# A change to a kernel

A Trainium2 kernel in Tile. Each change is traced through the code before it is run; then its result is given, and at the end why.

## The reference

~~~python
import jax, jax.numpy as jnp
from jax import lax
import numpy as np
D_MODEL = 1024
BATCH = 1
SEQ = 1024
DEPTH = 1
HEAD_DIM = 64
A_HEADS = 8
A_Q_RANK = 256
A_V_LATENT = 128
IDX_HEADS = 8
IDX_DIM = 64
B_HEADS = 8
D_FF = 2816
MAX_TOPK = 256
Q_BLOCK = 128
ROPE_THETA = 10000.0
EPS = 1e-6
A_WIDTH = A_HEADS * HEAD_DIM
B_WIDTH = B_HEADS * HEAD_DIM
IN_SPLITS = (A_Q_RANK, HEAD_DIM, A_V_LATENT, IDX_DIM, IDX_HEADS,
             B_WIDTH, B_WIDTH, B_WIDTH, D_MODEL, D_MODEL)
IN_COLS = sum(IN_SPLITS)
kernel_name = 'hybrid_dsa_stickbreak_macaron'
def rms_norm(x, g):
    xf = x.astype(jnp.float32)
    y = xf * lax.rsqrt(jnp.mean(xf * xf, axis=-1, keepdims=True) + EPS)
    return (y * g.astype(jnp.float32)).astype(x.dtype)
def swiglu(h, w_gate, w_up, w_down):
    return (jax.nn.silu(h @ w_gate) * (h @ w_up)) @ w_down
def rope_tables(positions, dim):
    inv_freq = ROPE_THETA ** (-jnp.arange(0, dim, 2, dtype=jnp.float32) / dim)
    ang = positions.astype(jnp.float32)[..., None] * inv_freq
    return jnp.cos(ang), jnp.sin(ang)
def apply_rope(x, cos, sin):
    xf = x.astype(jnp.float32)
    x1, x2 = jnp.split(xf, 2, axis=-1)
    return jnp.concatenate([x1 * cos - x2 * sin, x1 * sin + x2 * cos], axis=-1).astype(x.dtype)
def dsa_attention(q_a, k_a, v_a, q_idx, k_idx, w_idx, w_uv, top_k):
    bsz, seq = k_a.shape[0], k_a.shape[1]
    n_blocks = seq // Q_BLOCK
    key_pos = jnp.arange(seq)
    def block(i):
        q0 = i * Q_BLOCK
        qa = lax.dynamic_slice_in_dim(q_a, q0, Q_BLOCK, axis=1)
        qi = lax.dynamic_slice_in_dim(q_idx, q0, Q_BLOCK, axis=1)
        wi = lax.dynamic_slice_in_dim(w_idx, q0, Q_BLOCK, axis=1)
        t_pos = q0 + jnp.arange(Q_BLOCK)
        dots = jnp.einsum('bthd,bsd->bths', qi.astype(jnp.float32), k_idx.astype(jnp.float32))
        score = jnp.einsum('bths,bth->bts', jax.nn.relu(dots), wi.astype(jnp.float32))
        causal = key_pos[None, :] <= t_pos[:, None]
        score = jnp.where(causal[None], score, -jnp.inf)
        _, idx = lax.top_k(score, top_k)
        valid = idx <= t_pos[None, :, None]
        flat = idx.reshape(bsz, Q_BLOCK * top_k)[:, :, None]
        kg = jnp.take_along_axis(k_a, flat, axis=1).reshape(bsz, Q_BLOCK, top_k, HEAD_DIM)
        vg = jnp.take_along_axis(v_a, flat, axis=1).reshape(bsz, Q_BLOCK, top_k, A_V_LATENT)
        logits = jnp.einsum('bthd,btkd->bthk', qa.astype(jnp.float32), kg.astype(jnp.float32)) * (HEAD_DIM ** -0.5)
        logits = jnp.where(valid[:, :, None, :], logits, -jnp.inf)
        p = jax.nn.softmax(logits, axis=-1).astype(v_a.dtype)
        o_lat = jnp.einsum('bthk,btkc->bthc', p, vg)
        o = jnp.einsum('bthc,hcd->bthd', o_lat, w_uv)
        return o.reshape(bsz, Q_BLOCK, A_WIDTH)
    out = lax.map(block, jnp.arange(n_blocks))
    return out.transpose(1, 0, 2, 3).reshape(bsz, seq, A_WIDTH)
def stick_breaking_attention(q_b, k_b, v_b):
    bsz, seq = q_b.shape[0], q_b.shape[1]
    n_blocks = seq // Q_BLOCK
    key_pos = jnp.arange(seq)
    def block(i):
        q0 = i * Q_BLOCK
        qb = lax.dynamic_slice_in_dim(q_b, q0, Q_BLOCK, axis=1)
        t_pos = q0 + jnp.arange(Q_BLOCK)
        z = jnp.einsum('bthd,bshd->bhts', qb.astype(jnp.float32), k_b.astype(jnp.float32)) * (HEAD_DIM ** -0.5)
        strict = (key_pos[None, :] < t_pos[:, None])[None, None]
        log_not = jnp.where(strict, jax.nn.log_sigmoid(-z), 0.0)
        between = lax.cumsum(log_not, axis=3, reverse=True) - log_not
        log_a = jax.nn.log_sigmoid(z) + between
        a = jnp.where(strict, jnp.exp(log_a), 0.0).astype(v_b.dtype)
        o = jnp.einsum('bhts,bshd->bthd', a, v_b)
        return o.reshape(bsz, Q_BLOCK, B_WIDTH)
    out = lax.map(block, jnp.arange(n_blocks))
    return out.transpose(1, 0, 2, 3).reshape(bsz, seq, B_WIDTH)
def setup_inputs(seed: int = 0) -> dict:
    key = jax.random.key(seed)
    ks = jax.random.split(key, 24)
    f32 = jnp.float32
    def w(k, shape, fan_in):
        return jax.random.normal(k, shape, f32) * (fan_in ** -0.5)
    def gain(k, shape):
        return 1.0 + 0.02 * jax.random.normal(k, shape, f32)
    L = DEPTH
    return {
        'x': jax.random.normal(ks[0], (BATCH, SEQ, D_MODEL), f32),
        'positions': jnp.broadcast_to(jnp.arange(SEQ, dtype=jnp.int32), (BATCH, SEQ)),
        'g_ffn1': gain(ks[1], (L, D_MODEL)),
        'w1_gate': w(ks[2], (L, D_MODEL, D_FF), D_MODEL),
        'w1_up': w(ks[3], (L, D_MODEL, D_FF), D_MODEL),
        'w1_down': w(ks[4], (L, D_FF, D_MODEL), D_FF),
        'g_mix': gain(ks[5], (L, D_MODEL)),
        'w_in': w(ks[6], (L, D_MODEL, IN_COLS), D_MODEL),
        'g_cq': gain(ks[7], (L, A_Q_RANK)),
        'w_uq_a': w(ks[8], (L, A_Q_RANK, A_WIDTH), A_Q_RANK),
        'w_q_idx': w(ks[9], (L, A_Q_RANK, IDX_HEADS * IDX_DIM), A_Q_RANK),
        'g_q_a': gain(ks[10], (L, HEAD_DIM)),
        'g_k_a': gain(ks[11], (L, HEAD_DIM)),
        'w_uv_a': w(ks[12], (L, A_HEADS, A_V_LATENT, HEAD_DIM), A_V_LATENT),
        'w_o_a': w(ks[13], (L, A_WIDTH, D_MODEL), A_WIDTH),
        'w_o_b': w(ks[14], (L, B_WIDTH, D_MODEL), B_WIDTH),
        'w_out': w(ks[15], (L, D_MODEL, D_MODEL), D_MODEL),
        'g_ffn2': gain(ks[16], (L, D_MODEL)),
        'w2_gate': w(ks[17], (L, D_MODEL, D_FF), D_MODEL),
        'w2_up': w(ks[18], (L, D_MODEL, D_FF), D_MODEL),
        'w2_down': w(ks[19], (L, D_FF, D_MODEL), D_FF),
    }
def reference(x, positions, g_ffn1, w1_gate, w1_up, w1_down, g_mix, w_in, g_cq, w_uq_a, w_q_idx,
              g_q_a, g_k_a, w_uv_a, w_o_a, w_o_b, w_out, g_ffn2, w2_gate, w2_up, w2_down):
    bsz, seq, _ = x.shape
    top_k = min(MAX_TOPK, seq // 4)
    cos, sin = rope_tables(positions, HEAD_DIM)
    cos_h, sin_h = cos[:, :, None, :], sin[:, :, None, :]
    offsets = [int(o) for o in np.cumsum(IN_SPLITS)[:-1]]
    for l in range(DEPTH):
        x = x + 0.5 * swiglu(rms_norm(x, g_ffn1[l]), w1_gate[l], w1_up[l], w1_down[l])
        h = rms_norm(x, g_mix[l])
        proj = h @ w_in[l]
        (c_q, k_a, v_a, k_idx, w_idx, q_b, k_b, v_b, gate_a, gate_b) = jnp.split(proj, offsets, axis=-1)
        c_q = rms_norm(c_q, g_cq[l])
        q_a = (c_q @ w_uq_a[l]).reshape(bsz, seq, A_HEADS, HEAD_DIM)
        q_a = apply_rope(rms_norm(q_a, g_q_a[l]), cos_h, sin_h)
        k_a = apply_rope(rms_norm(k_a, g_k_a[l]), cos, sin)
        q_idx = apply_rope((c_q @ w_q_idx[l]).reshape(bsz, seq, IDX_HEADS, IDX_DIM), cos_h, sin_h)
        k_idx = apply_rope(k_idx, cos, sin)
        w_idx = w_idx * ((IDX_HEADS ** -0.5) * (IDX_DIM ** -0.5))
        y_a = dsa_attention(q_a, k_a, v_a, q_idx, k_idx, w_idx, w_uv_a[l], top_k)
        y_b = stick_breaking_attention(q_b.reshape(bsz, seq, B_HEADS, HEAD_DIM),
                                       k_b.reshape(bsz, seq, B_HEADS, HEAD_DIM),
                                       v_b.reshape(bsz, seq, B_HEADS, HEAD_DIM))
        merged = jax.nn.sigmoid(gate_a) * (y_a @ w_o_a[l]) + jax.nn.sigmoid(gate_b) * (y_b @ w_o_b[l])
        x = x + merged @ w_out[l]
        x = x + 0.5 * swiglu(rms_norm(x, g_ffn2[l]), w2_gate[l], w2_up[l], w2_down[l])
    return x
_drawn_inputs = setup_inputs
def setup_inputs(seed=0):
    import zlib
    import numpy as np
    out = dict(_drawn_inputs(seed))
    spreads = {}
    factors = {'g_ffn1': 5.455, 'g_mix': 5.095, 'g_cq': 8.0, 'g_q_a': 8.0, 'g_k_a': 8.0, 'g_ffn2': 7.616}
    for name, (base, spread) in spreads.items():
        noise = np.random.default_rng([zlib.crc32(name.encode()), seed]).standard_normal(out[name].shape)
        drawn = base * np.exp(spread * noise) if base else spread * noise
        out[name] = __import__('jax').numpy.asarray(drawn.astype(out[name].dtype))
    for name, factor in factors.items():
        out[name] = (out[name] * factor).astype(out[name].dtype)
    return out
~~~

## The kernel

This version passes the check below. Parts that the changes do not touch are left out, as marked.

~~~python
from contextlib import ExitStack
import concourse.bass as bass
import concourse.tile as tile
from concourse import mybir
from concourse._compat import with_exitstack
from concourse.masks import make_identity
F32 = mybir.dt.float32
F32R = mybir.dt.float32r
I32 = mybir.dt.int32
BF16 = mybir.dt.bfloat16
F16 = mybir.dt.float16
AF = mybir.ActivationFunctionType
ALU = mybir.AluOpType
AX = mybir.AxisListType
PSUM = bass.MemoryType.PSUM
DRAM = bass.MemoryType.DRAM
P = 128
S = 1024
D = 1024
NT = S // P
ND = D // P
DFF = 2816
NF = DFF // P
H = 8
HD = 64
QR = 256
VL = 128
TOPK = 256
EPS = 1e-6
NEG = -1e30
LOW = -3e38
C_CQ, C_KA, C_QB, C_KB, C_VB, C_GA, C_GB = 0, 256, 520, 1032, 1544, 2056, 3080
PI = 3.141592653589793
TWO_PI = 6.283185307179586
def _pieces(value, quantum_bits):
    out, rest = [], value
    for q in quantum_bits:
        c = round(rest * 2.0 ** q) / 2.0 ** q
        out.append(c)
        rest -= c
    out.append(rest)
    return out
def f32(ap):
    return ap.bitcast(F32)
def bc(ap, axis, n):
    a = ap.unsqueeze(axis)
    shape = list(a.shape)
    shape[axis] = n
    return a.to_broadcast(shape)
@with_exitstack
def trunk(ctx, tc, x, positions, g_ffn1, w1_gate, w1_up, w1_down, g_mix, w_in, g_cq, w_uq_a, w_q_idx,
# ... lines 52 to 54 left out
    cst = ctx.enter_context(tc.tile_pool(name="cst", bufs=1))
    small = ctx.enter_context(tc.tile_pool(name="small", bufs=4))
    dram = ctx.enter_context(tc.tile_pool(name="dram", bufs=1, space=DRAM))
    outer = ctx.enter_context(tc.tile_pool(name="outer", bufs=1))
    def rawt(name, shape=(P, 1024), dt=F32):
        return outer.tile(list(shape), dt, tag="raw", name=name, bufs=2)
    def wt(name):
        return outer.tile([P, 1024], F32R, tag="w", name=name, bufs=4)
    def ht(name, dt=F32R):
        return outer.tile([P, 1024], dt, tag="h", name=name, bufs=16)
    def early(n=6000):
        return tc.high_priority(offset=n)
    def sm(name, n=1, dt=F32):
        return small.tile([P, n], dt, name=name)
    ident = cst.tile([P, P], F32, name="ident")
    make_identity(nc, ident)
    mhalf = cst.tile([P, H], F32, name="mhalf")
    nc.vector.memset(mhalf, -0.5)
    def column(g, n, name):
        t = cst.tile([P, n], F32, name=name)
        nc.sync.dma_start(t, g[0].rearrange("(k p) -> p k", p=P))
        return t
# ... lines 77 to 80 left out
    def rsqrt(ss, n, dim):
        ms = sm("ms", n)
        nc.vector.tensor_scalar(ms, ss, 1.0 / dim, EPS, op0=ALU.mult, op1=ALU.add)
        rs = sm("rs", n)
        nc.gpsimd.tensor_tensor(rs, ms, mhalf[:, 0:n], op=ALU.pow)
        return rs
    def split(src, nm, view=None, rawt=rawt, wt=wt):
        raw = rawt(nm + "r")
        rv, n = (raw, 1024) if view is None else view(raw)
        nc.sync.dma_start(rv, src)
        wh = wt(nm + "h")
        nc.scalar.activation(wh[:, 0:n], raw[:, 0:n], AF.Copy)
        wl = wt(nm + "l")
        nc.gpsimd.tensor_tensor(wl[:, 0:n], raw[:, 0:n], f32(wh[:, 0:n]), op=ALU.subtract)
        return wh, wl
    def kview(k, n):
        return lambda raw: (raw[:, 0:k * n].rearrange("p (k f) -> p k f", k=k), k * n)
    def wcols(w, c0, n, k0, k, nm, **kw):
        return split(w[0, k0 * P:(k0 + k) * P, c0:c0 + n].rearrange("(k p) f -> p k f", p=P), nm, kview(k, n), **kw)
    def mm3(ps, ah, al, bh, bl, first, last):
        nc.tensor.matmul(ps, ah, bh, start=first, stop=False)
        nc.tensor.matmul(ps, ah, bl, start=False, stop=False)
        nc.tensor.matmul(ps, al, bh, start=False, stop=last)
    def norm_t(xs, gcol, psum, pool, nm):
        hi = [ht(f"{nm}hi{k}") for k in range(ND)]
        lo = [ht(f"{nm}lo{k}") for k in range(ND)]
        for half in range(2):
            xn = []
            for t in range(4 * half, 4 * half + 4):
                xnt = pool.tile([P, 1024], F32, tag="s", name=f"{nm}xn{t}")
# ... lines 111 to 116 left out
            for k in range(ND):
                ps = psum.tile([P, 512], F32, tag="d", name="pst", bufs=2)
# ... lines 119 to 124 left out
    def ffn(xs, hi, lo, wg, wu, wd, psum, pool, nm):
        G = {}
        WD = {}
        def s(name, dt=F32):
            return pool.tile([P, 1024], dt, tag="s", name=nm + name)
        def wrow(f):
            raw = rawt(f"{nm}rd{f}")
            nc.sync.dma_start(raw, wd[0, f * P:(f + 1) * P, :])
            wh = s(f"hd{f}", F32R)
            nc.scalar.activation(wh, raw, AF.Copy)
            wl = s(f"ld{f}", F32R)
            nc.gpsimd.tensor_tensor(wl, raw, f32(wh), op=ALU.subtract)
            WD[f] = wh, wl
        def proj(w):
            wh, wl = w
            ps = psum.tile([P, 1024], F32, tag="gu", name="psgu", bufs=3)
# ... lines 141 to 151 left out
        def act(f, pg, pu):
            sg = s(f"sg{f}")
            nc.scalar.activation(sg, pg, AF.Silu)
            nc.vector.tensor_mul(sg, sg, pu)
            gh = s(f"gh{f}", F32R)
            nc.vector.tensor_copy(gh, sg)
            gl = s(f"gl{f}", F32R)
            nc.vector.tensor_sub(gl, sg, f32(gh))
            G[f] = gh, gl
        def down(fs, t):
            m = slice(t * P, (t + 1) * P)
            for n in range(2):
                c = slice(n * 512, n * 512 + 512)
                ps = psum.tile([P, 512], F32, tag="d", name="psd", bufs=2)
                for i, f in enumerate(fs):
                    (gh, gl), (wh, wl) = G[f], WD[f]
                    nc.tensor.matmul(ps, gh[:, m], wh[:, c], start=(i == 0), stop=False)
                    nc.tensor.matmul(ps, gh[:, m], wl[:, c], start=False, stop=False)
                    nc.tensor.matmul(ps, gl[:, m], wh[:, c], start=False, stop=(i == len(fs) - 1))
                nc.vector.scalar_tensor_tensor(xs[t][:, c], ps, 0.5, xs[t][:, c], op0=ALU.mult, op1=ALU.add)
# ... lines 172 to 188 left out
    xd = dram.tile([S, D], F32, name="xd")
    qkd = {nm: dram.tile([512, S], F32, name=f"{nm}d") for nm in ("qh", "ql", "kh", "kl")}
    vd = dram.tile([S, 1024], F32, name="vd")
    gd = dram.tile([2 * D, S], F32, name="gd")
    qad = dram.tile([S, D], F32, name="qad")
    qid = dram.tile([S, D], F32, name="qid")
    kid = [dram.tile([P, S], F32, name=f"ki{p}d") for p in "hl"]
    kad = [dram.tile([P, S], F32, name=f"ka{p}d") for p in "hl"]
    vad = [dram.tile([P, S], F32, name=f"va{p}d") for p in "hl"]
    ybd = dram.tile([512, S], F32, name="ybd")
    obd = dram.tile([D, S], F32, name="obd")
    bd = dram.tile([P, 4224], BF16, name="bd")
    with tc.tile_pool(name="s1", bufs=25) as pool, tc.tile_pool(name="ps1", bufs=2, space=PSUM) as psum:
        xs = []
        for t in range(NT):
            xt = pool.tile([P, 1024], F32, tag="s", name=f"x{t}")
            nc.sync.dma_start(xt, x[0, t * P:(t + 1) * P, :])
            xs.append(xt)
        hi, lo = norm_t(xs, gcol1, psum, pool, "a")
        ffn(xs, hi, lo, w1_gate, w1_up, w1_down, psum, pool, "a")
        h2h, h2l = norm_t(xs, gcolm, psum, pool, "m")
        for t in range(NT):
            nc.sync.dma_start(xd[t * P:(t + 1) * P, :], xs[t])
    WI = cst.tile([P, NT, H], F32, name="WI")
    groups = ((7, 2, 3), (4, 5, 6))
    order = groups[0] + groups[1]
    boff = {}
    o = 0
    for i in order:
        boff[i] = o
        o += (i + 1) * P
    fp = tc.tile_pool(name="sf", bufs=1)
    fps = tc.tile_pool(name="psf", bufs=2, space=PSUM)
    with fp as fpool, fps as fpsum:
        junks = [fpool.tile([P, 1024], BF16, name=f"junk{e}") for e in "va"]
        def evt(name, dt=F32R):
            return fpool.tile([P, 1024], dt, tag="ev", name=name, bufs=2)
        def fbank(name):
            return fpsum.tile([P, 512], F32, tag="f", name=name, bufs=2)
        with tc.tile_pool(name="s2", bufs=1) as pool, tc.tile_pool(name="ps2", bufs=6, space=PSUM) as psum:
            def s(name, tag="s", bufs=4, dt=F32, shape=(P, 1024)):
                return pool.tile(list(shape), dt, tag=tag, name=name, bufs=bufs)
            def bank(name, tag="p"):
                return psum.tile([P, 512], F32, tag=tag, name=name, bufs=3)
            NW = 264
            mw = dict(rawt=lambda name: s(name, "rawM", 1, shape=(P, 4 * NW)),
                      wt=lambda name: s(name, "wM", 4, F32R, (P, 4 * NW)))
            rope = s("rope", "rope", 2)
            cos2 = rope[:, 0:512].rearrange("p (t d) -> p t d", t=NT)
            sin2 = rope[:, 512:1024].rearrange("p (t d) -> p t d", t=NT)
            ropeq = s("ropeq", "rope", 2)
            qcos = ropeq[:, 0:512].rearrange("p (t d) -> p t d", t=NT)
            qsin = ropeq[:, 512:1024].rearrange("p (t d) -> p t d", t=NT)
            posi = cst.tile([P, NT], I32, name="posi")
            nc.sync.dma_start(posi, positions[0].rearrange("(t p) -> p t", p=P))
            posf = cst.tile([P, NT], F32, name="posf")
            nc.vector.tensor_copy(posf, posi)
            freq = cst.tile([P, 32], F32, name="freq")
            nc.sync.dma_start(freq, inv_freq.partition_broadcast(P))
            gq = cst.tile([P, HD], F32, name="gq")
            nc.sync.dma_start(gq, g_q_a[0].partition_broadcast(P))
            gk = cst.tile([P, HD], F32, name="gk")
            nc.sync.dma_start(gk, g_k_a[0].partition_broadcast(P))
            tmp = s("ropet", "s")
            ang, n_, nh, nl = (tmp[:, j * 256:(j + 1) * 256] for j in range(4))
            a3 = lambda a: a.rearrange("p (t d) -> p t d", t=NT)
            nc.vector.tensor_mul(a3(ang), bc(posf, 2, 32), bc(freq, 1, NT))
            MAG = 12582912.0
            nc.vector.tensor_scalar(n_, ang, 1.0 / TWO_PI, MAG, op0=ALU.mult, op1=ALU.add)
            nc.vector.tensor_scalar(n_, n_, -MAG, None, op0=ALU.add)
            nc.vector.tensor_scalar(nh, n_, 1.0 / 2048, MAG, op0=ALU.mult, op1=ALU.add)
            nc.vector.tensor_scalar(nh, nh, -MAG, 2048.0, op0=ALU.add, op1=ALU.mult)
            nc.vector.tensor_sub(nl, n_, nh)
            for c in _pieces(TWO_PI, (10, 23, 36)):
                for part in (nh, nl):
                    nc.vector.scalar_tensor_tensor(ang, part, -c, ang, op0=ALU.mult, op1=ALU.add)
            def wrap(a, m):
                nc.vector.tensor_scalar(m, a, PI, -TWO_PI, op0=ALU.is_gt, op1=ALU.mult)
                nc.vector.tensor_add(a, a, m)
                nc.vector.tensor_scalar(m, a, -PI, TWO_PI, op0=ALU.is_lt, op1=ALU.mult)
                nc.vector.tensor_add(a, a, m)
# ... lines 270 to 285 left out
            W = [wcols(w_in, C_CQ, QR, 4 * j, 4, f"wcq{j}", **mw) for j in range(2)]
# ... lines 287 to 310 left out
            W = [wcols(w_in, C_KA, NW, 4 * j, 4, f"wka{j}", **mw) for j in range(2)]
            KK = s("KK")
# ... lines 313 to 315 left out
            for t in range(NT):
                m = slice(t * P, (t + 1) * P)
                ps = bank("pska", "q")
                for k in range(ND):
                    wh, wl = (w[:, (k % 4) * NW:(k % 4 + 1) * NW] for w in W[k // 4])
# ... lines 321 to 323 left out
                nc.vector.tensor_sub(val[:, m], ps[:, 64:192], f32(vah[:, m]))
                nc.vector.tensor_scalar(WI[:, t, :], ps[:, 256:264], (H ** -0.5) * (HD ** -0.5), None, op0=ALU.mult)
            nc.sync.dma_start(vad[0], f32(vah))
            nc.sync.dma_start(vad[1], f32(val))
# ... lines 328 to 330 left out
            ss = sm("ss8", NT)
            nc.vector.tensor_reduce(ss, t1v, axis=AX.X, op=ALU.add)
            rs = rsqrt(ss, NT, HD)
            nc.vector.tensor_mul(KK4[:, :, 0, :], KK4[:, :, 0, :], bc(rs, 2, HD))
            nc.vector.tensor_mul(KK4[:, :, 0, :], KK4[:, :, 0, :], bc(gk, 1, NT))
            for a, nm in ((1, "i"), (0, "a")):
                t1 = s("kt1", "s")
                p1 = t1[:, 0:512].rearrange("p (t d) -> p t d", t=NT)
                p2 = t1[:, 512:1024].rearrange("p (t d) -> p t d", t=NT)
                nc.vector.tensor_mul(p1, KK4[:, :, a, :], cos2)
                nc.vector.tensor_mul(p2.rearrange("p t (s d) -> p t s d", s=2),
                                     KK4[:, :, a, :].rearrange("p t (s d) -> p t s d", s=2)[:, :, ::-1, :],
                                     sin2.rearrange("p t (s d) -> p t s d", s=2))
                kd = s("kdup", "s")
                nc.vector.tensor_add(kd.rearrange("p (t a d) -> p t a d", t=NT, a=2), bc(p1, 2, 2), bc(p2, 2, 2))
                kh, kl = s(f"k{nm}h", dt=F32R), s(f"k{nm}l", dt=F32R)
                for half in range(2):
                    ps = bank("pskt")
                    for q in range(4):
                        t = 4 * half + q
                        nc.tensor.transpose(ps[:, q * P:(q + 1) * P], kd[:, t * P:(t + 1) * P], ident)
                    cols = slice(half * 512, half * 512 + 512)
                    nc.scalar.activation(kh[:, cols], ps, AF.Copy)
                    nc.vector.tensor_sub(kl[:, cols], ps, f32(kh[:, cols]))
                for d, k_ in zip(kid if a else kad, (kh, kl)):
                    nc.sync.dma_start(d, f32(k_))
            def qstack(W, t, ct, st, norm, nm):
                m = slice(t * P, (t + 1) * P)
                ps = bank("psq", "q")
                for j in range(2):
                    c = slice(j * 512, j * 512 + 512)
                    mm3(ps, cqh[j][:, m], cql[j][:, m], W[0][:, c], W[1][:, c], j == 0, j == 1)
                q = s("qx", "qx", 2)
                p1, p2 = q[:, 0:512], q[:, 512:1024]
                v = lambda a: a.rearrange("p (h d) -> p h d", h=H)
                v4 = lambda a: a.rearrange("p (h s d) -> p h s d", h=H, s=2)
                if norm:
                    nc.scalar.activation(p1, ps, AF.Square)
                    ss = sm("ss8", H)
                    nc.vector.tensor_reduce(ss, v(p1), axis=AX.X, op=ALU.add)
                    rs = rsqrt(ss, H, HD)
                nc.vector.tensor_mul(v(p1), v(ps), bc(ct[:, t, :], 1, H))
                nc.vector.tensor_mul(v4(p2), v4(ps)[:, :, ::-1, :],
                                     bc(st[:, t, :].rearrange("p (s d) -> p s d", s=2), 1, H))
                if norm:
                    nc.gpsimd.tensor_tensor(p1, p1, p2, op=ALU.add)
                    nc.vector.tensor_mul(v(p1), v(p1), bc(rs, 2, HD))
                qd = s("qdup", "qd", 2)
                qd4 = qd.rearrange("p (h a d) -> p h a d", h=H, a=2)
                if norm:
                    nc.vector.tensor_copy(qd4, bc(v(p1), 2, 2))
                else:
                    nc.gpsimd.tensor_tensor(qd4, bc(v(p1), 2, 2), bc(v(p2), 2, 2), op=ALU.add)
                QS = s(nm, "qs", 2, F32R)
                for half in range(2):
                    ps = bank("psqt")
                    for q in range(4):
                        h = 4 * half + q
                        nc.tensor.transpose(ps[:, q * P:(q + 1) * P], qd[:, h * P:(h + 1) * P], ident)
                    cols = slice(half * 512, half * 512 + 512)
                    nc.scalar.activation(QS[:, cols], ps, AF.Copy)
                    nc.vector.tensor_sub(QS[64:128, cols], ps[64:128, :], f32(QS[64:128, cols]))
                return QS
            Wi = wcols(w_q_idx, 0, 512, 0, 2, "wqi", **mw)
            Wq = wcols(w_uq_a, 0, 512, 0, 2, "wuq", **mw)
            for i in order:
                QS = qstack(Wi, i, cos2, sin2, False, "qsi")
                nc.sync.dma_start(qid[i * P:(i + 1) * P, :], f32(QS))
            for t in range(NT):
                QS = qstack(Wq, t, qcos, qsin, True, "qsa")
                nc.sync.dma_start(qad[t * P:(t + 1) * P, :], f32(QS))
        def proj_qk(pr):
            for base, nh_, nl_, sc in ((C_QB, "qh", "ql", HD ** -0.5), (C_KB, "kh", "kl", 1.0)):
                with early():
                    wh, wl = wcols(w_in, base + pr * P, P, 0, ND, f"w{nh_}{pr}")
                th, tl_ = evt("evh"), evt("evl")
                for half in range(2):
                    cols = slice(half * 512, half * 512 + 512)
                    ps = fbank("psqk")
                    for k in range(ND):
                        c = slice(k * P, (k + 1) * P)
                        mm3(ps, wh[:, c], wl[:, c], h2h[k][:, cols], h2l[k][:, cols], k == 0, k == ND - 1)
                    with early():
                        nc.scalar.activation(th[:, cols], ps, AF.Copy, scale=sc)
                        nc.vector.scalar_tensor_tensor(tl_[:, cols], ps, sc, f32(th[:, cols]), op0=ALU.mult,
                                                       op1=ALU.subtract)
                nc.sync.dma_start(qkd[nh_][pr * P:(pr + 1) * P, :], f32(th))
                nc.sync.dma_start(qkd[nl_][pr * P:(pr + 1) * P, :], f32(tl_))
        def proj_v(n):
            with early():
                W = [wcols(w_in, C_VB + n * 256, 256, 4 * j, 4, f"wvb{n}{j}") for j in range(2)]
            for t in range(NT):
                m = slice(t * P, (t + 1) * P)
                ps = fbank("psvb")[:, 0:256]
                for k in range(ND):
                    wh, wl = (w[:, (k % 4) * 256:(k % 4 + 1) * 256] for w in W[k // 4])
                    mm3(ps, h2h[k][:, m], h2l[k][:, m], wh, wl, k == 0, k == ND - 1)
                ev = evt("evv")[:, 0:512]
                e4 = ev.rearrange("p (h a d) -> p h a d", h=4, a=2)
                p3 = ps.rearrange("p (h d) -> p h d", h=4)
                with early():
                    nc.scalar.activation(e4[:, :, 0, :], p3, AF.Copy)
                    nc.vector.tensor_sub(e4[:, :, 1, :], p3, f32(e4[:, :, 0, :]))
                nc.sync.dma_start(vd[m, n * 512:n * 512 + 512], f32(ev))
        with tc.tile_pool(name="s3", bufs=1) as pool, tc.tile_pool(name="ps3", bufs=2, space=PSUM) as psum:
            def s(name, tag="s", bufs=6, dt=F32, shape=(P, 1024)):
                return pool.tile(list(shape), dt, tag=tag, name=name, bufs=bufs)
            score = {}
            kih, kil = s("kih", "kT", 2, F32R), s("kil", "kT", 2, F32R)
            for t, d in ((kih, kid[0]), (kil, kid[1])):
                nc.sync.dma_start(f32(t), d)
            def indexer(group):
                for q, i in enumerate(group):
                    nk = (i + 1) * P
                    QS = s("qsi", "qs", 2, F32R)
                    nc.sync.dma_start(f32(QS), qid[i * P:(i + 1) * P, :])
                    acc = s(f"u{i}", f"u{q}", 1, shape=(P, (8, 6, 7)[q] * P))[:, 0:nk]
                    for h in range(H):
                        r = s("relu", "relu", 2)
                        for c0 in range(0, nk, 512):
                            n = min(512, nk - c0)
                            w = max(n, 256)
                            ps = psum.tile([P, 512], F32, tag="i", name="psdot", bufs=1)
                            lh = QS[:, h * P:(h + 1) * P]
                            nc.tensor.matmul(ps[:, 0:w], lh, kih[:, c0:c0 + w], start=True, stop=False)
                            nc.tensor.matmul(ps[:, 0:w], lh, kil[:, c0:c0 + w], start=False, stop=True)
                            nc.scalar.activation(r[:, c0:c0 + n], ps[:, 0:n], AF.Relu)
                        wv = WI[:, i, h:h + 1]
                        if h == 0:
                            nc.vector.tensor_scalar(acc, r[:, 0:nk], wv, None, op0=ALU.mult)
                        else:
                            nc.vector.scalar_tensor_tensor(acc, r[:, 0:nk], wv, acc, op0=ALU.mult, op1=ALU.add)
                    nc.gpsimd.affine_select(acc[:, i * P:nk], acc[:, i * P:nk], pattern=[[-1, P]],
                                            compare_op=ALU.is_ge, fill=LOW, base=0, channel_multiplier=1)
                    score[i] = acc
            def topk(group, gi):
                n = len(group)
                def tl(name, dt=F32):
                    return cst.tile([P, n], dt, name=f"{name}{gi}")
                cnt, sig, kth, thr = tl("cnt"), tl("sig"), tl("kth"), tl("thr")
                T, cand, m = tl("T", I32), tl("cand", I32), tl("m", I32)
                def count(op, th):
                    for b, i in enumerate(group):
                        nc.vector.tensor_scalar(junks[0][:, 0:(i + 1) * P], score[i], th if th == 0.0 else th[:, b:b + 1], 0.0,
                                                op0=op, op1=ALU.add, accum_out=cnt[:, b:b + 1])
                def flip():
                    for b, i in enumerate(group):
                        nc.vector.tensor_scalar(score[i], score[i], sig[:, b:b + 1], None, op0=ALU.mult)
                guard = []
                def high():
                    g = tc.high_priority(offset=6000)
                    g.__enter__()
                    guard.append(g)
                def low():
                    guard.pop().__exit__(None, None, None)
                high()
                count(ALU.is_ge, 0.0)
                nc.vector.tensor_scalar(sig, cnt, float(TOPK), 2.0, op0=ALU.is_ge, op1=ALU.mult)
                nc.vector.tensor_scalar(sig, sig, -1.0, None, op0=ALU.add)
                for b, i in enumerate(group):
                    nk = (i + 1) * P
                    a, d = (2 * TOPK - 1.0 - nk) / 2, (nk + 1.0) / 2
                    c = slice(b, b + 1)
                    nc.vector.tensor_scalar(kth[:, c], sig[:, c], a, d, op0=ALU.mult, op1=ALU.add)
                    nc.vector.tensor_scalar(thr[:, c], kth[:, c], 2.0, -float(nk), op0=ALU.mult, op1=ALU.add)
                flip()
# ... lines 497 to 513 left out
                nc.vector.tensor_tensor(hi16, hi16, m, op=ALU.add)
                nc.vector.tensor_scalar(lo16, lo16, 0xFFFF, None, op0=ALU.bitwise_and)
                nc.vector.scalar_tensor_tensor(cand, hi16, 16, lo16, op0=ALU.logical_shift_left, op1=ALU.bitwise_or)
                Tf, cf = T.bitcast(F32), cand.bitcast(F32)
                count(ALU.is_ge, cf)
                fix = tl("fix")
                nc.vector.tensor_tensor(fix, cnt, kth, op=ALU.is_ge)
                nc.vector.tensor_tensor(cf, cf, Tf, op=ALU.subtract)
                nc.vector.tensor_tensor(cf, cf, fix, op=ALU.mult)
                nc.vector.tensor_tensor(Tf, Tf, cf, op=ALU.add)
                nc.vector.tensor_mul(Tf, Tf, sig)
                flip()
                rem = tl("rem")
                for b, i in enumerate(group):
                    nk = (i + 1) * P
                    eq, cum = (s(n_, "x4", 3, F16)[:, 0:nk] for n_ in ("eq", "cum"))
                    gt = score[i]
                    c = slice(b, b + 1)
                    nc.vector.tensor_scalar(eq, score[i], Tf[:, c], None, op0=ALU.is_equal)
                    nc.vector.tensor_scalar(gt, score[i], Tf[:, c], 0.0, op0=ALU.is_gt, op1=ALU.add, accum_out=cnt[:, c])
                    nc.vector.tensor_scalar(rem[:, c], cnt[:, c], -1.0, float(TOPK), op0=ALU.mult, op1=ALU.add)
                    nc.vector.tensor_tensor_scan(cum, eq, eq, 0.0, op0=ALU.add, op1=ALU.bypass)
                    nc.vector.scalar_tensor_tensor(eq, cum, rem[:, c], eq, op0=ALU.is_le, op1=ALU.mult)
                    nc.vector.tensor_add(gt, gt, eq)
                    bias = s("bias", "x4", 3, dt=BF16)[:, 0:nk]
                    nc.vector.tensor_scalar(bias, gt, -NEG, NEG, op0=ALU.mult, op1=ALU.add)
                    nc.sync.dma_start(bd[:, boff[i]:boff[i] + nk], bias)
                low()
            proj_v(0)
            proj_qk(0)
            indexer(groups[0])
            topk(groups[0], 0)
            proj_qk(1)
            proj_v(1)
            indexer(groups[1])
            topk(groups[1], 1)
            proj_qk(2)
            proj_qk(3)
            tmp = s("ones", "yt", 1, shape=(P, 512))
            ones, uu = tmp[:, 0:P], tmp[:, P:2 * P]
            nc.vector.memset(ones, 1.0)
            nc.gpsimd.affine_select(uu, ones, pattern=[[-1, P]], compare_op=ALU.is_ge, fill=0.0, base=0,
                                    channel_multiplier=1)
            U = s("U", "U", 1, F32R, (P, P))
            nc.vector.tensor_copy(U, uu)
            V = s("V", "V", 1, F32R, (P, P))
            nc.vector.tensor_sub(V, ones, uu)
            for h in range(H):
                r = slice(h * HD, (h + 1) * HD)
                vv = s("vv", "v", 2, F32R)
                nc.sync.dma_start(f32(vv.rearrange("p (j d) -> p j d", j=NT)),
                                  vd[:, h * P:(h + 1) * P].rearrange("(j p) d -> p j d", p=P))
                ks = s("ks", "ks", 2, F32R)
                nc.sync.dma_start(f32(ks[0:HD, :]), qkd["kh"][r, :])
                nc.sync.dma_start(f32(ks[HD:P, :]), qkd["kl"][r, :])
                for c in range(2):
                    cols = slice(c * 512, c * 512 + 512)
                    qq = s("qq", "qq", 2, F32R)
                    for a in range(2):
                        z = slice(a * HD, (a + 1) * HD)
                        nc.sync.dma_start(f32(qq[z, 0:512]), qkd["qh"][r, cols])
                        nc.sync.dma_start(f32(qq[z, 512:1024]), qkd["ql"][r, cols])
                    Cp = psum.tile([P, 512], F32, tag="C", name="psC", bufs=2)
                    Yp = psum.tile([P, 512], F32, tag="y", name="psy", bufs=1)
                    jmax = 4 * c + 3
                    for j in range(jmax, -1, -1):
                        off = max(0, min(j * P - 512 * c, 256))
                        w = 512 - off
                        kc = slice(j * P, (j + 1) * P)
                        zp = psum.tile([P, 512], F32, tag="z", name="psz", bufs=2)
                        nc.tensor.matmul(zp[:, 0:w], ks[:, kc], qq[:, off:512], start=True, stop=False)
                        nc.tensor.matmul(zp[:, 0:w], ks[:, kc], qq[:, 512 + off:1024], start=False, stop=True)
                        t1 = s("st1", "t1", 4)
                        zs, sp = t1[:, 0:w], t1[:, 512:512 + w]
                        nc.scalar.activation(zs, zp[:, 0:w], AF.Copy)
                        if j >= 4 * c:
                            mw = (j + 1) * P - 512 * c - off
                            nc.gpsimd.affine_select(zs[:, 0:mw], zs[:, 0:mw], pattern=[[1, mw]], compare_op=ALU.is_gt,
                                                    fill=NEG, base=512 * c + off - j * P, channel_multiplier=-1)
                        nc.vector.tensor_scalar(sp.bitcast(I32), zs.bitcast(I32), -2147483648, None, op0=ALU.bitwise_or)
                        nc.scalar.activation(sp, sp, AF.Exp)
                        nc.scalar.activation(sp, sp, AF.Ln, bias=1.0)
                        nc.vector.scalar_tensor_tensor(sp, zs, 0.0, sp, op0=ALU.max, op1=ALU.add)
                        t3 = s("st3", "t3", 3, F32R)
                        sh, sl = t3[:, 0:w], t3[:, 512:512 + w]
                        nc.vector.tensor_copy(sh, sp)
                        nc.gpsimd.tensor_tensor(sl, sp, f32(sh), op=ALU.subtract)
                        cp = Cp[:, off:512]
                        nc.tensor.matmul(cp, U, sh, start=(j == jmax), stop=False, skip_group_check=True)
                        nc.tensor.matmul(cp, U, sl, start=False, stop=True, skip_group_check=True)
                        nc.vector.tensor_sub(zs, zs, cp)
                        if j:
                            nc.tensor.matmul(cp, V, sh, start=False, stop=False, skip_group_check=True)
                            nc.tensor.matmul(cp, V, sl, start=False, stop=True, skip_group_check=True)
                        nc.scalar.activation(zs, zs, AF.Exp)
                        t4 = s("st4", "t4", 2, F32R)
                        ah, al = t4[:, 0:w], t4[:, 512:512 + w]
                        nc.vector.tensor_copy(ah, zs)
                        nc.vector.tensor_sub(al, zs, f32(ah))
                        yp = Yp[:, off:512]
                        nc.tensor.matmul(yp, vv[:, kc], ah, start=(j == jmax), stop=False, skip_group_check=True)
                        nc.tensor.matmul(yp, vv[:, kc], al, start=False, stop=(j == 0), skip_group_check=True)
                    yt = s("yt", "yt", 1, shape=(P, 512))[0:HD]
                    nc.scalar.activation(yt, Yp[HD:P, :], AF.Copy)
                    nc.vector.tensor_add(yt, Yp[0:HD, :], yt)
                    nc.sync.dma_start(ybd[r, cols], yt)
            for g in range(2 * ND):
                with early():
                    wh, wl = wcols(w_in, C_GA + g * P, P, 0, ND, f"wg{g}")
                ev = evt("evg", F32)
                for half in range(2):
                    cols = slice(half * 512, half * 512 + 512)
                    ps = fbank("psg")
# ... lines 627 to 636 left out
    with tc.tile_pool(name="s4", bufs=1) as pool, tc.tile_pool(name="ps4", bufs=2, space=PSUM) as psum:
        def s(name, tag="s", bufs=6, dt=F32, shape=(P, 1024)):
            return pool.tile(list(shape), dt, tag=tag, name=name, bufs=bufs)
# ... lines 640 to 650 left out
        OT = None
        for i in range(NT):
# ... lines 653 to 661 left out
            QS = s("qsa", "qs", 2, F32R)
            nc.sync.dma_start(f32(QS), qad[i * P:(i + 1) * P, :])
            if i % 2 == 0:
                OT = [(s(f"oh{g}", "o", 4, F32R), s(f"ol{g}", "o", 4, F32R)) for g in range(2)]
            for g in range(2):
                E = []
                for q in range(4):
                    h = 4 * g + q
                    lp = psum.tile([P, 1024], F32, tag="L", name="psL", bufs=2)
# ... lines 671 to 687 left out
                op = psum.tile([P, 512], F32, tag="o", name="pso", bufs=1)
                for j in range(i + 1):
                    kc = slice(j * P, (j + 1) * P)
                    pp = psum.tile([P, 512], F32, tag="pT", name="pspT", bufs=2)
# ... lines 692 to 704 left out
            if i % 2:
                cols = slice((i - 1) * P, (i + 1) * P)
                for pr in range(4):
                    yp = psum.tile([P, 512], F32, tag="pT", name="psya", bufs=2)[:, 0:256]
# ... lines 709 to 720 left out
        for d in range(0, ND, 2):
            wh, wl = wcols(w_o_b, d * P, 2 * P, 0, 4, f"wob{d}")
            for e in range(2):
                ob = s("ob", "ob", 2)
                for half in range(2):
                    cols = slice(half * 512, half * 512 + 512)
                    ps = psum.tile([P, 512], F32, tag="f", name="psob", bufs=1)
# ... lines 728 to 732 left out
    with tc.tile_pool(name="s6", bufs=25) as pool, tc.tile_pool(name="ps6", bufs=2, space=PSUM) as psum:
        xs = []
        for t in range(NT):
            xt = pool.tile([P, 1024], F32, tag="s", name=f"x2{t}")
            nc.sync.dma_start(xt, xd[t * P:(t + 1) * P, :])
            xs.append(xt)
        MH, ML = [], []
        for d in range(0, ND, 2):
            wh, wl = wcols(w_o_a, d * P, 2 * P, 0, 4, f"woa{d}")
            for e in range(2):
# ... lines 743 to 750 left out
                ps = psum.tile([P, 1024], F32, tag="gu", name="psm", bufs=3)
# ... lines 752 to 758 left out
                mh = pool.tile([P, 1024], F32R, tag="s", name=f"mh{d + e}")
                ml = pool.tile([P, 1024], F32R, tag="s", name=f"ml{d + e}")
# ... lines 761 to 764 left out
        for n in range(4):
            W = [wcols(w_out, n * 256, 256, 4 * j, 4, f"wout{n}{j}") for j in range(2)]
            c = slice(n * 256, n * 256 + 256)
            for t in range(NT):
                m = slice(t * P, (t + 1) * P)
                ps = psum.tile([P, 512], F32, tag="d", name="psout", bufs=2)[:, 0:256]
# ... lines 771 to 778 left out
_INS = ['x', 'positions', 'g_ffn1', 'w1_gate', 'w1_up', 'w1_down', 'g_mix', 'w_in', 'g_cq', 'w_uq_a', 'w_q_idx',
        'g_q_a', 'g_k_a', 'w_uv_a', 'w_o_a', 'w_o_b', 'w_out', 'g_ffn2', 'w2_gate', 'w2_up', 'w2_down']
_OUTS = [((1, 1024, 1024), 'float32')]
def kernel(**inputs):
# ... lines 783 to 791 left out
    for name, a in feed.items():
        arrays[f"in_{name}_dram"] = a
        args.append(nc.dram_tensor(f"in_{name}_dram", a.shape, _mybir.dt.from_np(a.dtype), kind="ExternalInput").ap())
    for i, (shape, dtype) in enumerate(_OUTS):
        dt = _mybir.dt.from_np(_np.dtype(dtype))
        args.append(nc.dram_tensor(f"out_{i}_dram", shape, dt, kind="ExternalOutput").ap())
# ... lines 798 to 803 left out
~~~

## The check

Each version is built for the chip and then run in the instruction-level simulator with its race detector on. The run must end, and the outputs must be finite and agree with the reference within bounds. A version can fail by a data race, a semaphore race, a deadlock, NaN or inf, wrong values, a read of memory that it has not written, or a refusal by the build. The simulator fills memory that was never written with NaN and refuses most reads of bytes that still belong to an earlier tile. Tile gives a tile its slot at its first write; tiles of one tag take their slots in the order in which the code first writes them, while other ready work may be reordered; a deadlock over slots is found when the kernel is built. The race detector takes semaphore waits and drains, with what follows from them, as order. Queue order serves between TensorE's matmuls and transposes, except in the row-tile case below; on another engine it does not order a compute instruction's write after an earlier compute instruction's read, whatever the distance. It also counts as data races, when nothing orders them, two engines on one PSUM bank and 32-partition quadrant, reads included; two matmuls from different row tiles of one tiling mode into one bank and quadrant; and two Pool instructions in which different Q7 cores both read or both write the same 16 partitions, the cores being counted from each operand's start partition. A wait on an engine's compute instruction covers its earlier compute instructions. Most reads of SBUF or PSUM bytes last written under another tensor's name are refused, padding included.

## Change 1, to the kernel above

~~~diff
--- before.py
+++ after.py
@@ -1,4 +1,5 @@
 from contextlib import ExitStack
+from itertools import zip_longest
 import concourse.bass as bass
 import concourse.tile as tile
 from concourse import mybir
@@ -218,18 +219,42 @@
         boff[i] = o
         o += (i + 1) * P
     fp = tc.tile_pool(name="sf", bufs=1)
-    fps = tc.tile_pool(name="psf", bufs=2, space=PSUM)
+    fps = tc.tile_pool(name="psf", bufs=1, space=PSUM)
     with fp as fpool, fps as fpsum:
         junks = [fpool.tile([P, 1024], BF16, name=f"junk{e}") for e in "va"]
         def evt(name, dt=F32R):
             return fpool.tile([P, 1024], dt, tag="ev", name=name, bufs=2)
         def fbank(name):
-            return fpsum.tile([P, 512], F32, tag="f", name=name, bufs=2)
+            return fpsum.tile([P, 512], F32, tag="f", name=name, bufs=1)
+        score = {}
+        def utile(q, i):
+            return fpool.tile([P, (8, 6, 7)[q] * P], F32, tag=f"u{q}", name=f"u{i}", bufs=1)[:, 0:(i + 1) * P]
+        def indexer(i, q, QS, relu, bank):
+            nk = (i + 1) * P
+            acc = utile(q, i)
+            for h in range(H):
+                r = relu()
+                for c0 in range(0, nk, 512):
+                    n = min(512, nk - c0)
+                    w = max(n, 256)
+                    ps = bank()
+                    lh = QS[:, h * P:(h + 1) * P]
+                    nc.tensor.matmul(ps[:, 0:w], lh, kidx[0][:, c0:c0 + w], start=True, stop=False)
+                    nc.tensor.matmul(ps[:, 0:w], lh, kidx[1][:, c0:c0 + w], start=False, stop=True)
+                    nc.scalar.activation(r[:, c0:c0 + n], ps[:, 0:n], AF.Relu)
+                wv = WI[:, i, h:h + 1]
+                if h == 0:
+                    nc.vector.tensor_scalar(acc, r[:, 0:nk], wv, None, op0=ALU.mult)
+                else:
+                    nc.vector.scalar_tensor_tensor(acc, r[:, 0:nk], wv, acc, op0=ALU.mult, op1=ALU.add)
+            nc.gpsimd.affine_select(acc[:, i * P:nk], acc[:, i * P:nk], pattern=[[-1, P]], compare_op=ALU.is_ge,
+                                    fill=LOW, base=0, channel_multiplier=1)
+            score[i] = acc
         with tc.tile_pool(name="s2", bufs=1) as pool, tc.tile_pool(name="ps2", bufs=6, space=PSUM) as psum:
             def s(name, tag="s", bufs=4, dt=F32, shape=(P, 1024)):
                 return pool.tile(list(shape), dt, tag=tag, name=name, bufs=bufs)
             def bank(name, tag="p"):
-                return psum.tile([P, 512], F32, tag=tag, name=name, bufs=3)
+                return psum.tile([P, 512], F32, tag=tag, name=name, bufs=3 if tag == "p" else 4)
             NW = 264
             mw = dict(rawt=lambda name: s(name, "rawM", 1, shape=(P, 4 * NW)),
                       wt=lambda name: s(name, "wM", 4, F32R, (P, 4 * NW)))
@@ -343,7 +368,10 @@
                                      sin2.rearrange("p t (s d) -> p t s d", s=2))
                 kd = s("kdup", "s")
                 nc.vector.tensor_add(kd.rearrange("p (t a d) -> p t a d", t=NT, a=2), bc(p1, 2, 2), bc(p2, 2, 2))
-                kh, kl = s(f"k{nm}h", dt=F32R), s(f"k{nm}l", dt=F32R)
+                if a:
+                    kidx = kh, kl = [mw["wt"](f"k{nm}{p}")[:, 0:S] for p in "hl"]
+                else:
+                    kh, kl = s(f"k{nm}h", dt=F32R), s(f"k{nm}l", dt=F32R)
                 for half in range(2):
                     ps = bank("pskt")
                     for q in range(4):
@@ -392,10 +420,13 @@
                     nc.vector.tensor_sub(QS[64:128, cols], ps[64:128, :], f32(QS[64:128, cols]))
                 return QS
             Wi = wcols(w_q_idx, 0, 512, 0, 2, "wqi", **mw)
-            Wq = wcols(w_uq_a, 0, 512, 0, 2, "wuq", **mw)
-            for i in order:
+            for q, i in enumerate(groups[0]):
+                QS = qstack(Wi, i, cos2, sin2, False, "qsi")
+                indexer(i, q, QS, lambda: s("relu"), lambda: bank("psdot", "q"))
+            for i in groups[1]:
                 QS = qstack(Wi, i, cos2, sin2, False, "qsi")
                 nc.sync.dma_start(qid[i * P:(i + 1) * P, :], f32(QS))
+            Wq = wcols(w_uq_a, 0, 512, 0, 2, "wuq", **mw)
             for t in range(NT):
                 QS = qstack(Wq, t, qcos, qsin, True, "qsa")
                 nc.sync.dma_start(qad[t * P:(t + 1) * P, :], f32(QS))
@@ -435,34 +466,6 @@
         with tc.tile_pool(name="s3", bufs=1) as pool, tc.tile_pool(name="ps3", bufs=2, space=PSUM) as psum:
             def s(name, tag="s", bufs=6, dt=F32, shape=(P, 1024)):
                 return pool.tile(list(shape), dt, tag=tag, name=name, bufs=bufs)
-            score = {}
-            kih, kil = s("kih", "kT", 2, F32R), s("kil", "kT", 2, F32R)
-            for t, d in ((kih, kid[0]), (kil, kid[1])):
-                nc.sync.dma_start(f32(t), d)
-            def indexer(group):
-                for q, i in enumerate(group):
-                    nk = (i + 1) * P
-                    QS = s("qsi", "qs", 2, F32R)
-                    nc.sync.dma_start(f32(QS), qid[i * P:(i + 1) * P, :])
-                    acc = s(f"u{i}", f"u{q}", 1, shape=(P, (8, 6, 7)[q] * P))[:, 0:nk]
-                    for h in range(H):
-                        r = s("relu", "relu", 2)
-                        for c0 in range(0, nk, 512):
-                            n = min(512, nk - c0)
-                            w = max(n, 256)
-                            ps = psum.tile([P, 512], F32, tag="i", name="psdot", bufs=1)
-                            lh = QS[:, h * P:(h + 1) * P]
-                            nc.tensor.matmul(ps[:, 0:w], lh, kih[:, c0:c0 + w], start=True, stop=False)
-                            nc.tensor.matmul(ps[:, 0:w], lh, kil[:, c0:c0 + w], start=False, stop=True)
-                            nc.scalar.activation(r[:, c0:c0 + n], ps[:, 0:n], AF.Relu)
-                        wv = WI[:, i, h:h + 1]
-                        if h == 0:
-                            nc.vector.tensor_scalar(acc, r[:, 0:nk], wv, None, op0=ALU.mult)
-                        else:
-                            nc.vector.scalar_tensor_tensor(acc, r[:, 0:nk], wv, acc, op0=ALU.mult, op1=ALU.add)
-                    nc.gpsimd.affine_select(acc[:, i * P:nk], acc[:, i * P:nk], pattern=[[-1, P]],
-                                            compare_op=ALU.is_ge, fill=LOW, base=0, channel_multiplier=1)
-                    score[i] = acc
             def topk(group, gi):
                 n = len(group)
                 def tl(name, dt=F32):
@@ -541,12 +544,18 @@
                 low()
             proj_v(0)
             proj_qk(0)
-            indexer(groups[0])
             topk(groups[0], 0)
             proj_qk(1)
+            kidx = [s(f"ki{p}", "kT", 2, F32R) for p in "hl"]
+            for t, d in zip(kidx, kid):
+                nc.sync.dma_start(f32(t), d)
+            for q, i in enumerate(groups[1]):
+                QS = s("qsi", "qs", 1, F32R)
+                nc.sync.dma_start(f32(QS), qid[i * P:(i + 1) * P, :])
+                indexer(i, q, QS, lambda: s("relu", "relu", 2),
+                        lambda: psum.tile([P, 512], F32, tag="i", name="psdot", bufs=1))
+            topk(groups[1], 1)
             proj_v(1)
-            indexer(groups[1])
-            topk(groups[1], 1)
             proj_qk(2)
             proj_qk(3)
             tmp = s("ones", "yt", 1, shape=(P, 512))
@@ -558,7 +567,7 @@
             nc.vector.tensor_copy(U, uu)
             V = s("V", "V", 1, F32R, (P, P))
             nc.vector.tensor_sub(V, ones, uu)
-            for h in range(H):
+            def stick(h, order):
                 r = slice(h * HD, (h + 1) * HD)
                 vv = s("vv", "v", 2, F32R)
                 nc.sync.dma_start(f32(vv.rearrange("p (j d) -> p j d", j=NT)),
@@ -566,15 +575,15 @@
                 ks = s("ks", "ks", 2, F32R)
                 nc.sync.dma_start(f32(ks[0:HD, :]), qkd["kh"][r, :])
                 nc.sync.dma_start(f32(ks[HD:P, :]), qkd["kl"][r, :])
-                for c in range(2):
+                for c in order:
                     cols = slice(c * 512, c * 512 + 512)
-                    qq = s("qq", "qq", 2, F32R)
+                    qq = s("qq", "qq", 3, F32R)
                     for a in range(2):
                         z = slice(a * HD, (a + 1) * HD)
                         nc.sync.dma_start(f32(qq[z, 0:512]), qkd["qh"][r, cols])
                         nc.sync.dma_start(f32(qq[z, 512:1024]), qkd["ql"][r, cols])
                     Cp = psum.tile([P, 512], F32, tag="C", name="psC", bufs=2)
-                    Yp = psum.tile([P, 512], F32, tag="y", name="psy", bufs=1)
+                    Yp = psum.tile([P, 512], F32, tag="y", name="psy", bufs=2)
                     jmax = 4 * c + 3
                     for j in range(jmax, -1, -1):
                         off = max(0, min(j * P - 512 * c, 256))
@@ -613,10 +622,16 @@
                         yp = Yp[:, off:512]
                         nc.tensor.matmul(yp, vv[:, kc], ah, start=(j == jmax), stop=False, skip_group_check=True)
                         nc.tensor.matmul(yp, vv[:, kc], al, start=False, stop=(j == 0), skip_group_check=True)
+                        yield
                     yt = s("yt", "yt", 1, shape=(P, 512))[0:HD]
                     nc.scalar.activation(yt, Yp[HD:P, :], AF.Copy)
                     nc.vector.tensor_add(yt, Yp[0:HD, :], yt)
                     nc.sync.dma_start(ybd[r, cols], yt)
+            def heads(e):
+                for h in range(e, H, 2):
+                    yield from stick(h, (e, 1 - e))
+            for _ in zip_longest(heads(0), heads(1)):
+                pass
             for g in range(2 * ND):
                 with early():
                     wh, wl = wcols(w_in, C_GA + g * P, P, 0, ND, f"wg{g}")
~~~

### Trace

1. Hunks in order.
- Import of `zip_longest`.
- `fps`/`fbank`: tag `f` goes from 2 banks to 1. `score`, `utile` and `indexer` move up to the `sf` level, and tags `u0..u2` now sit in `fpool`.
- `bank`: tag `q` gets 4 bufs, `p` keeps 3.
- K loop: for `a=1`, `kh, kl` come from tag `wM`, cut to 0:1024, and are kept as `kidx`.
- Group 0 is indexed in s2. `qid` is written only for group 1, and `Wq` loads later.
- s3: the old indexer goes. `topk(groups[0])` is followed by `proj_qk(1)`, then the `kT` loads and group 1 with `qs` at 1 buf. `proj_v(1)` comes after `topk(groups[1], 1)`.
- The stick loop becomes generator `stick(h, order)`, with `qq` 3 bufs and `y` 2 bufs. Two head streams interleave at each `yield`.

2. PSUM banks. In s2: `f` 1 + `p` 3 + `q` 4 = 8. In s3: `f` 1 + `i` 1 + `C` 2 + `y` 2 + `z` 2 = 8. The PSUM page gives eight 2 KiB banks per partition, and each [P,512] F32 tile is one bank. Both totals are exactly full and fit. The later `s4` block stands outside `with fp as fpool, fps as fpsum`.

3. SBUF in s3. The `u` tags are (8+6+7)*512 = 10752 B; they leave s3 and enter sf, so the sum is unchanged. `qs` loses 4096 and `qq` gains 4096. Net zero against a passing total.

4. SBUF in s2 grows by 10752 B. Printed tags: `wM` 16896, `rawM` 4224, `s` 16384, `rope` 8192, `qx` 8192, `qd` 8192, `qs` 8192 = 70272; with `u`, 81024. Old s3's printed tags are 105984 (`u` 10752, `kT` 8192, `qs` 8192, `relu` 8192, `x4` 6144, `yt` 2048, `U`+`V` 1024, `v` 8192, `ks` 8192, `qq` 8192, `t1` 16384, `t3` 12288, `t4` 8192) beside the same outer pools, and that fitted. About 24960 B is therefore left for s2 tags in the hidden lines, such as `cqh`/`cql` (four 4096 B tiles if they own a tag, 16384). The full total cannot be formed; nothing printed exceeds the space.

5. Names. Is `kidx` bound when `indexer` runs? `kidx = kh, kl = [...]` runs at trunk level in the `a=1` trip, the first one, and `indexer` is called after the loop. The comprehension's `nm` is "i", giving names kih, kil. In s3, `kidx` is rebound to the `kT` tiles before group 1 uses it. `lambda: s("relu")` resolves `s` at call time, while s2's `s` is current. The `bank` parameter shadows the outer function without harm. `mw` in the stick code was an overwrite of the dict; now it is local to `stick`.

6. `wM` slots, 4 of them. The four Wka tiles are last read in the `pska` loop. Then kih and kil take two; Wi's wh and wl take the other two. Group 0 reads kidx and Wi; group 1's qstack reads Wi. Would Wq find a slot? It is requested after both loops, when kidx and Wi have no later readers, apart from kidx's DMA to `kid`, which is already issued in code. Had Wq stayed before the indexing it would have been a fifth and sixth live tile; `Wq = wcols(...)` stands after `for i in groups[1]`.

7. Are all read bytes of kidx written? Two halves write columns 0:512 and 512:1024 by ACT and DVE. The tile is 1056 wide, but the view stops at 1024. Group 0 widths: i=7 gives 512+512; i=2 gives 384; i=3 gives 512. Group 1: i=4 gives 512, then n=128 with w=256, ending at 768; i=5 ends at 768; i=6 at 896. No read passes 1024. In s2 the operands are F32R written as F32R by `activation` and `tensor_sub`, like QS itself.

8. QS in s2 is now read directly instead of through `qid`. Its values come from `QS[:, cols]` followed by the subtraction in rows 64:128, the same bytes the DMA used to store. `qid` rows for 7, 2 and 3 are not written any more; the only printed reader takes groups[1] = 4, 5, 6, all written. WI is filled for all t in the earlier `pska` loop.

9. Tag `s` in s2, 4 slots: relu tiles come after KK, kt1, kdup, kah and kal, whose last uses are earlier in code. Each relu dies at its accumulate, so one or two are live. `q` banks: each psdot is read by one Relu and dies. The tile dependencies order the ACT read against the next TensorE write of that bank.

10. `u` slots: u0 holds i=7 then i=4; u1 2 then 5; u2 3 then 6. Sizes 8, 6 and 7 blocks cover 8,3,4 and 5,6,7 blocks. The second occupants' first writes follow `topk(groups[0], 0)`, whose reads of score[7], [2], [3] all precede in code. Part of topk is hidden, but the whole call precedes.

11. One `f` bank: can it block itself? `proj_qk` writes a half, evacuates into `th`/`tl_`, then asks for the next half. Only one is live at a time; `ev` holds th and tl in 2 slots, freed by the DMAs. `proj_v` has one bank and one ev per t. The gate loop's evacuation is partly hidden; its printed line asks for one `psg` per half. `early()` moves evacuation forward but not the order of first writes within a tag.

12. Interleaved stick. heads(0): h=0 with c=0 (4 yields), c=1 (8). heads(1): h=1 with c=1 (8), c=0 (4). Both switch heads on resume 13.
Trip 1: vv, ks, qq, Cp, Yp for h0, iteration j=3; then for h1, j=7. Live: v 2, ks 2, qq 2 of 3, C 2, y 2.
Trip 5: heads(0) drains Yp(0,c0) by `activation` and `tensor_add` before the new Yp and Cp are first written; the old qq and Cp ended in trip 4.
Trip 9: the same for heads(1).
Trip 13: h0's tail, then vv, ks for h2 can take h0's slots, last read in trip 12; h1's vv and ks are also last read in trip 12, and after its tail h3 can take their slots. At no point does live demand exceed bufs, so the earliest unfinished instruction in code order can always get its slot.

13. Temporaries: t1 (4), t3 (3), t4 (2) and z (2) are born and dead inside one j iteration, before `yield`. yt has one slot: the "ones" tile dies after U and V, and each yt is finished through its DMA in the same tail.

14. Do the interleaved accumulations disturb each other's has_written bits? The Trainium skill's PSUM page says a starting matmul clears only its bank and quadrants. Cp and Yp of the two streams are different tiles, hence different banks. Inside one bank the order is unchanged: at c=0, j=3 start lands at 256:512, and j=1 later fills 0:256 onto clear bits.

15. Is the final tail run? After 48 yields, `zip_longest` calls both generators once more: heads(0) writes its last yt and ends, a fill is used, then heads(1) writes its last and ends. Plain `zip` would have dropped the second tail. All 16 (h, c) blocks of `ybd` are written. `stick` reads qkd and vd after all four `proj_qk` and both `proj_v` in code.

16. Weighing: no fault survives. The riskiest new access is group 0's read of kidx in `wM` slots, closed by the Wq load standing after both index loops. The remaining doubt is s2's SBUF total with its hidden tags. The forecast is a pass.

Verdict before the run: it passes the check (chance of passing: 86 in 100).

### Result

The version passed the check.

## Why change 1 passed

A near version produced NaN or inf:

~~~text
NonfiniteError: ybd_96 has 32768 nan elements, 25%
~~~

From that version to this one:

~~~diff
--- before.py
+++ after.py
@@ -1,3 +1,4 @@
 from contextlib import ExitStack
+from itertools import zip_longest
 import concourse.bass as bass
 import concourse.tile as tile
@@ -630,5 +631,5 @@
                 for h in range(e, H, 2):
                     yield from stick(h, (e, 1 - e))
-            for _ in zip(heads(0), heads(1)):
+            for _ in zip_longest(heads(0), heads(1)):
                 pass
             for g in range(2 * ND):
~~~

It holds because the last unfinished head still gets its tail. Each block of `ybd` is written after the `yield`, by `nc.sync.dma_start(ybd[r, cols], yt)`, so a generator must be resumed once more after its final yield. Each stream has four heads of 4 + 8 yields, 48 in all.

On the 49th round `heads(0)` writes its last block and ends. Under `zip(heads(0), heads(1))`, the loop stops there and `heads(1)` is not resumed. Its order is `(e, 1 - e)` with e = 1, so its pending block is h = 7, c = 0: `ybd` rows 448:512, columns 0:512. That is 64 * 512 = 32768 elements, the message's count. Its 25% would be of 131072 elements, likely one 128-row read of 1024 columns, since all of `ybd` has 524288.

`zip_longest`, with its import, fills in for the ended stream and resumes `heads(1)`, which runs `activation`, `tensor_add` and the DMA. The rule is Python's, seen in the code; the NaN comes from the simulator's fill of unwritten memory. On a chip (not run) the dropped block would hold whatever DRAM held.

The trace in hindsight. The forecast was right. Step 15 decided it: it counted 48 yields and said plain `zip` would have dropped the second tail, as the near version's run shows. Step 16 ranked the `wM` slots as the riskiest access instead; no run shows that order failing.

Step 14 is false in "j=1 later fills 0:256": at c = 0, j = 1, off = min(128, 256) = 128, so `Cp[:, off:512]` covers 128:512, and only j = 0 reaches 0:128. Its conclusion survives.

Step 4 could not form the `s2` total, step 10 leaned on `topk` lines left out, and step 11 on the partly hidden gate loop. The pass settles that the space fits and that no slot deadlock arises.

To carry over. When a loop is turned into generators driven in step, check that each is resumed after its last `yield`, since any write placed after it is lost if the driver stops at the first stream to end.
